# Two blocks: retention, gated LRU, state-space mixing, feed-forward layers, routed experts

A Trainium2 kernel in raw Bass, and a series of changes to it. Each change is traced through the code, then its result is given.

The sync engine streams weight units of 4096 columns through six ring slots; `slot_full` tells the PE that a unit has landed, and `slot_used` tells the sync engine that a slot may be loaded again. Dense matmul results rotate through PSUM banks 0 to 5, with one `bank_full` and one `bank_read` semaphore per bank, while bank 6 takes the norm sums and bank 7 the modulation values. ACT evaluates the table functions and copies out of PSUM, DVE does the elementwise work, and named semaphores in `s` order the engines and, through `settle`, an engine behind itself. The expert part loops over rounds, turns and two pairs per turn: a gather into banks 2 and 3, gate and up matmuls, an output matmul into banks 4 and 5, and a scatter through banks 6 and 7 that DVE adds into `macc`. The PE, ACT and DVE run the same loop counts and meet through counts computed from `pair` and `turns`.

## The inputs

The reference program's inputs, by name, type and shape:

~~~text
x: float32 [1, 256, 1024]
ret_w_in: float32 [1, 1024, 6144]
ret_w_out: float32 [1, 2048, 1024]
lru_w_in: float32 [1, 1024, 3072]
lru_conv_w: float32 [1, 4, 1536]
lru_conv_b: float32 [1, 1536]
lru_gate_w: float32 [1, 2, 6, 256, 256]
lru_gate_b: float32 [1, 2, 6, 256]
lru_a_param: float32 [1, 1536]
lru_w_out: float32 [1, 1536, 1024]
norm_g: float32 [2, 4, 1024]
ffn_w_in: float32 [2, 1024, 5632]
ffn_w_out: float32 [2, 2816, 1024]
c_2: float32 [1, 1024]
ctx_2: float32 [1, 256, 1024]
c_ctx_2: float32 [1024]
w_mod_2: float32 [1, 1024, 6144]
b_mod_2: float32 [1, 6144]
norm1_2: float32 [1, 1024]
w_in_2: float32 [1, 1024, 3616]
conv_w_2: float32 [1, 5, 2048]
conv_b_2: float32 [1, 2048]
dt_bias_2: float32 [1, 2, 16]
a_log_2: float32 [1, 2, 16]
d_skip_2: float32 [1, 16]
ssd_norm_2: float32 [1, 1024]
w_four_2: float32 [1, 4, 128, 128]
w_out_2: float32 [1, 1536, 1024]
norm2_2: float32 [1, 1024]
w_rg_2: float32 [1, 1024, 4]
b_rg_2: float32 [1, 4]
w_re_2: float32 [1, 4, 1024, 8]
b_re_2: float32 [1, 4, 8]
w_eg_2: float32 [1, 32, 1024, 512]
w_eu_2: float32 [1, 32, 1024, 512]
w_ed_2: float32 [1, 32, 512, 1024]
final_norm_2: float32 [1024]
~~~

## The kernel

This version passes the check below. Parts that the changes do not touch are left out, as marked.

~~~python
from contextlib import ExitStack
import numpy as np
import concourse.bass as bass
from concourse import mybir
F32 = mybir.dt.float32
I32 = mybir.dt.int32
ALU = mybir.AluOpType
ACT = mybir.ActivationFunctionType
AX_X = mybir.AxisListType.X
P = 128
T = 256
D = 1024
KD = D // P
EPS = 1e-6
HEADS, DK, DV = 4, 256, 512
KV = HEADS * DV // P
LW = 1536
KL = LW // P
LCONV = 4
LPAD = LCONV - 1
FF = 2816
KF = FF // P
SH, SP_, SG_, SN = 16, 64, 4, 128
KX, KB = D // P, SG_ * SN // P
CONV = 5
CPAD = CONV // 2
ND = 2 * SH
FG = 4
NG, NJ, FE = 4, 8, 512
NE = NG * NJ
KE = FE // P
CAP = 64
UNIT = 4096
BPU = UNIT // P
RING = 6
ROT = 6
STAT, MODB = 6, 7
_VEC = [("norm_g", 8 * KD), ("lconv_w", LCONV * KL), ("lconv_b", KL), ("lgate_b", 2 * KL), ("a_param", KL),
# ... lines 39 to 45 left out
NVEC = _n
STREAM = [("mod", 0, 2), ("ret_q", 0, 2), ("ret_k", 0, 2), ("ret_g", 0, 4), ("ret_v", 0, 4), ("ret_out", 0, 4),
# ... lines 48 to 56 left out
DENSE = _n
EXPERT_UNITS = 3 * NE
BODY = 12
TILE, _seq = {}, []
def _tiles(name, n):
    _seq.extend((name, i) for i in range(n))
# ... lines 63 to 78 left out
TURN_LAG = 3
# ... lines 80 to 113 left out
def two_blocks(nc, a, out):
    ctx = ExitStack()
    with ctx:
        def sb(name, shape, dt=F32):
            return ctx.enter_context(nc.sbuf_tensor(name, shape, dt))
        def sem(name):
            return ctx.enter_context(nc.semaphore(name))
        ps = ctx.enter_context(nc.psum_tensor("ps", [P, 8, 512], F32))
        ring = [sb(f"ring{s}", [P, UNIT]) for s in range(RING)]
        X = sb("X", [P, KD, T])
# ... lines 124 to 139 left out
        HM = sb("HM", [P, 2 * KD, T])
        SQ = sb("SQ", [P, KD, T])
        work = sb("work", [P, 13888])
        H, M = HM[:, 0:KD, :], HM[:, KD:2 * KD, :]
# ... lines 144 to 146 left out
        def cut(v, *dims):
            if len(dims) == 1:
                return v
            if len(dims) == 2:
                return v.rearrange("p (a b) -> p a b", b=dims[1])
            return v.rearrange("p (a b c) -> p a b c", b=dims[1], c=dims[2])
        def at(off, *dims, of=None):
            return cut((work if of is None else of)[:, off:off + int(np.prod(dims))], *dims)
        def col(name, i=0, n=1, rows=P):
            return vec[0:rows, VOFF[name][0] + i:VOFF[name][0] + i + n]
        q, k, v, sg = at(0, HEADS * 2, T), at(2048, HEADS * 2, T), at(4096, 2, HEADS * DV), at(8192, KV, T)
# ... lines 158 to 168 left out
        lr_tail = at(12324, KL - KD, T)
        sp8, nsp8 = small[:, 96:96 + KL], small[:, 108:108 + KL]
        lsp = at(120, 3, KL, of=small)
        def r_tiles(i, n=1):
            return M[:, i:i + n, :] if i < KD else lr_tail[:, i - KD:i - KD + n, :]
        hcat = cut(flat_hm, KD, 2 * T)
        pad3 = at(0, 3, 2, T + 2 * CPAD)
        conv2 = at(1024, 2, 2, T, of=flat_sq)
        wctx = act2[:, :, 0:T]
        ctxT = at(1560, KD, T)
        xs_lat, b_lat, c_lat = at(1560, KX, T), at(3608, KB, T), at(4632, KB, T)
        xs_tok, b_tok = at(5656, 4, D), at(9752, 2, KB * P)
        mix = at(10776, KX + FG, T)
        h0 = at(0, SG_, 512, of=flat_sq)
        dtx, dta, dtb, dtc = (flat_sq[0:ND, 512 * i:512 * i + 512] for i in range(4))
        scr = flat_cst[0:ND, 2048:2560]
# ... lines 185 to 209 left out
        bank_full = [sem(f"bank_full{i}") for i in range(ROT)]
        bank_read = [sem(f"bank_read{i}") for i in range(ROT)]
        s = {n: sem(n) for n in (
            "ld_x", "ld_vec", "ld_glob", "ld_ret", "ld_ssd", "ld_ctx", "ld_wdt", "ld_wfour", "ld_route",
            "ones_set", "csil_ready", "sq_ready", "stats_full", "rstd_ready", "h_ready", "x_ready", "rope_done",
            "on_ready", "omv_ready", "ors_ready", "pads_zero", "uc_ready", "lsp_dve", "lsp_act", "a_ready",
            "th_ready", "lsq_arg", "lsq_ready", "go_ready", "mod_full", "mod_ready", "conv_ready", "wt_ready",
            "dt_dve", "dt_act", "dt_ready", "tok6_ready", "xw_ready", "ea_ready", "dec_ready",
            "m_ready", "even_head", "y_ready", "exp_arg", "exp_ready", "msk_ready", "route_ready", "moe_init",
            "eq_ready", "sel_ready", "gath_full", "xg_ready", "sc_full", "sc_free", "gu_full", "gs_ready",
            "hx_ready", "y_full", "yp_ready", "out_done", "dve_step", "act_step")}
        def bank(t):
            return ps[:, t % ROT, :]
        def await_room(pe, t):
            if t >= ROT:
                pe.wait_ge(bank_read[t % ROT], t // ROT)
        def await_full(eng, t):
            eng.wait_ge(bank_full[t % ROT], t // ROT + 1)
        def await_read(eng, t):
            eng.wait_ge(bank_read[t % ROT], t // ROT + 1)
        NORMS = [("h", 0), ("x", 0), ("h", 1), ("x", 1), ("h", 2), ("x", 2), ("h", 3), ("x", 3), ("h", 4), ("h", 5),
                 ("h", 6), ("h", 7), ("h", 8)]
        def await_norm(eng, n):
            kind, i = NORMS[n]
            eng.wait_ge(s["h_ready"] if kind == "h" else s["x_ready"], (KD if kind == "h" else 4) * (i + 1))
        block = ctx.enter_context(nc.Block())
        @block.sync
        def _(sp):
            sp.dma_start(vec[:, :], a["vec"]).then_inc(s["ld_vec"], 16)
            sp.dma_start(X[:, :, :], a["x"]).then_inc(s["ld_x"], 16)
            for u in range(DENSE):
                if u >= RING:
                    sp.wait_ge(slot_used[u % RING], u // RING)
                sp.dma_start(ring[u % RING][:, :], a["dense"][u]).then_inc(slot_full[u % RING], 16)
            def expert_round(r):
                with sp.Fori(0, EXPERT_UNITS // BODY) as b:
                    for j in range(BODY):
                        u = DENSE + j
                        sp.wait_ge(slot_used[u % RING], b * (BODY // RING) + r * (EXPERT_UNITS // RING) + u // RING)
                        sp.dma_start(ring[u % RING][:, :], a["experts"][bass.ds(b * BODY + j, 1)]
                                     .rearrange("u p n -> (u p) n")).then_inc(slot_full[u % RING], 16)
            expert_round(0)
            sp.wait_ge(s["route_ready"], 1)
# ... lines 253 to 260 left out
        def _(pool):
# ... lines 262 to 269 left out
            pool.dma_start(ctxT, a["ctx"]).then_inc(s["ld_ctx"], 16)
            pool.wait_ge(s["tok6_ready"], 1)
            pool.dma_start(wfour, a["wfour"]).then_inc(s["ld_wfour"], 16)
            pool.wait_ge(s["y_ready"], KX)
            pool.dma_start(wroute, a["wroute"]).then_inc(s["ld_route"], 16)
        @block.tensor
        def _(pe):
            left = []
            def weights(name, i):
                u = UNIT_AT[name, i]
                pe.wait_ge(slot_full[u % RING], 16 * (u // RING + 1))
                if u:
                    left.append(slot_used[(u - 1) % RING])
                return ring[u % RING]
            def mm(o, l, r, start, stop, inc=None):
                i = pe.matmul(o, l, r, start=start, stop=stop)
                if left:
                    assert inc is None
                    i.then_inc(left.pop(), 1)
                elif inc is not None:
                    i.then_inc(inc, 1)
# ... lines 291 to 304 left out
            def modulation(i):
                w = weights("mod", i)
                if i == 0:
                    pe.wait_ge(s["csil_ready"], 1)
                for m in range(4):
                    for c in range(KD):
                        b = m * KD + c
                        mm(ps[:, MODB, (4 * i + m) * 2:(4 * i + m) * 2 + 2], w[:, b * P:(b + 1) * P], csil[:, c, :],
                           c == 0, c == KD - 1, s["mod_full"] if m == 3 and c == KD - 1 else None)
            def norm_sums(squares):
                for j in range(4):
                    squares(j)
                    for c in (2 * j, 2 * j + 1):
                        mm(ps[:, STAT, 0:T], ones[:, :], SQ[:, c, :], c == 0, c == KD - 1,
                           s["stats_full"] if c == KD - 1 else None)
            def squares_of_input(i):
                return lambda j: pe.wait_ge(s["sq_ready"], 4 * i + j + 1)
            def squares_of_tiles(name):
                return lambda j: await_read(pe, TILE[name, j])
            def h_tiles(i):
                return lambda c: pe.wait_ge(s["h_ready"], KD * i + c + 1)
            def turned(t, srcs, last=True):
                for n, src in enumerate(srcs):
                    i = pe.transpose(bank(t)[:, n * P:(n + 1) * P], src, ident[:, :])
                i.then_inc(bank_full[t % ROT], 1)
# ... lines 330 to 344 left out
            def scores(h):
                t = TILE[f"s{h}", 0]
                await_room(pe, t)
                pe.wait_ge(s["rope_done"], 4 + h + 1)
                for c in range(2):
                    mm(bank(t)[:, 0:T], k[:, 2 * h + c, 0:P], q[:, 2 * h + c, :], c == 0, c == 1)
                for c in range(2):
                    mm(bank(t)[:, T:T + P], k[:, 2 * h + c, P:T], q[:, 2 * h + c, P:T], c == 0, c == 1,
                       bank_full[t % ROT] if c == 1 else None)
            def values(h):
                await_read(pe, TILE[f"s{h}", 0])
                await_read(pe, TILE["v", 2 * h + 1])
                t0, t1 = TILE[f"o{h}", 0], TILE[f"o{h}", 1]
                await_room(pe, t0)
                mm(bank(t0), sT[:, h % 2, 0:P], v[:, 0, h * DV:(h + 1) * DV], True, True, bank_full[t0 % ROT])
                await_room(pe, t1)
                mm(bank(t1), sT[:, h % 2, P:T], v[:, 0, h * DV:(h + 1) * DV], True, False)
                mm(bank(t1), sT[:, h % 2, T:T + P], v[:, 1, h * DV:(h + 1) * DV], False, True, bank_full[t1 % ROT])
            def turn_head(h):
                for tau in range(2):
                    t = TILE[f"t{h}", tau]
                    await_room(pe, t)
                    await_read(pe, TILE[f"o{h}", tau])
                    turned(t, [on[:, (2 * h + tau) % 4, c * P:(c + 1) * P] for c in range(4)])
# ... lines 369 to 380 left out
            def ffn(layer, i):
                gemm(f"ffn_in{layer}", f"ffn_in{layer}", 2 * KF, KD, lambda c: H[:, c, :], h_tiles(i))
                gemm(f"ffn_out{layer}", f"ffn_out{layer}", KD, KF, lambda c: hidden[:, c, :],
                     lambda c: await_read(pe, TILE[f"ffn_in{layer}", c // 2 * 2 + 1]))
# ... lines 385 to 404 left out
            modulation(7)
            gemm("lru_out", "lru_out", KD, KL, lambda c: li[:, c, :], lambda c: pe.wait_ge(s["go_ready"], c // 4 + 1))
            modulation(8)
            norm_sums(squares_of_tiles("lru_out"))
# ... lines 409 to 416 left out
            def turn(m):
                pe.wait_ge(s["wt_ready"], m + 1)
                t = TILE["turn", m]
                await_room(pe, t)
                blocks = [wctx[:, m % 2, 0:P], wctx[:, m % 2, P:T]]
                if m < KX:
                    blocks += [xs_lat[:, m, 0:P], xs_lat[:, m, P:T]]
                turned(t, blocks)
# ... lines 425 to 445 left out
            await_room(pe, t)
            pe.wait_ge(s["dt_ready"], 1)
            for n, src in enumerate((a_lat[:, 0:P], a_lat[:, P:T], dtx[:, T:T + P], dtx[:, T + P:2 * T],
                                     dtx[:, 0:P], dtx[:, P:T])):
                i = pe.transpose(bank(t)[:, n * ND:(n + 1) * ND], src, ident[0:ND, 0:ND])
            i.then_inc(bank_full[t % ROT], 1)
            pe.wait_ge(s["xw_ready"], 4)
            await_read(pe, TILE["turn", KX + KB - 1])
            await_read(pe, TILE["turn", KX + KB - 2])
            for g in range(SG_):
                t = TILE["state", g]
                await_room(pe, t)
                for d in range(2):
                    for tau in range(2):
                        mm(bank(t)[:, d * 256:(d + 1) * 256], b_tok[:, tau, g * P:(g + 1) * P],
                           xw[:, 2 * d + tau, g * 256:(g + 1) * 256], tau == 0, tau == 1,
                           bank_full[t % ROT] if d == 1 and tau == 1 else None)
            pe.wait_ge(s["wt_ready"], KX + 2 * KB)
            for kind, i in head_order():
                if kind == "cb":
# ... lines 466 to 477 left out
                else:
# ... lines 479 to 481 left out
                    if i == 0:
                        await_read(pe, TILE["state", 2])
                        await_read(pe, TILE["state", 3])
                    pe.wait_ge(s["m_ready"], i + 1)
                    rows = slice((i % 2) * SP_, (i % 2 + 1) * SP_)
                    xh = [xs_tok[:, 2 + j, i * SP_:(i + 1) * SP_] for j in range(2)]
# ... lines 488 to 543 left out
            for j in range(4):
                await_read(pe, TILE["t_tok", j])
            pe.wait_ge(s["route_ready"], 1)
            pe.wait_ge(s["moe_init"], 1)
            n_rounds = pe.value_load(rounds[0:1, 0:1], min_val=1, max_val=T // CAP)
            def scatter(use0, n0, par):
                for part in range(4):
                    pe.wait_ge(s["sc_free"], use0 + (n0 + part + 1))
                    for m in range(2):
                        c = 2 * part + m
                        i = pe.matmul(ps[:, 6 + (n0 + part) % 2, m * T:(m + 1) * T], yp[:, c * P:(c + 1) * P],
                                      SGt[:, par, :], start=True, stop=True)
                    i.then_inc(s["sc_full"], 1)
            with pe.Fori(0, n_rounds) as r:
                with pe.Fori(0, EXPERT_UNITS // BODY) as b:
                    turns = r * (EXPERT_UNITS // BODY) + b
                    for par in range(2):
                        pair = turns * 2 + par
                        def expert_weights(j):
                            u = DENSE + 6 * par + j
                            pe.wait_ge(slot_full[u % RING], turns * (16 * BODY // RING) + 16 * (u // RING + 1))
                            left.append(slot_used[(u - 1) % RING])
                            return ring[u % RING]
                        pe.wait_ge(s["sel_ready"], pair + 1)
                        pe.wait_ge(s["xg_ready"], pair * 2)
                        for c in range(KD):
                            for tau in range(2):
                                i = pe.matmul(ps[:, 2 + c // 4, (c % 4) * P:(c % 4 + 1) * P],
                                              t_tok[:, tau, c * P:(c + 1) * P], S2[:, par, tau * P:(tau + 1) * P],
                                              start=tau == 0, stop=tau == 1)
                        i.then_inc(s["gath_full"], 1)
                        pe.wait_ge(s["sc_free"], turns * 10 + (5 * par + 1))
                        for tau in range(2):
                            i = pe.transpose(ps[:, 6 + 5 * par % 2, tau * P:(tau + 1) * P],
                                             SGb[:, par, tau * P:(tau + 1) * P], ident[:, :])
                        i.then_inc(s["sc_full"], 1)
                        pe.wait_ge(s["yp_ready"], pair)
                        scatter(turns * 10, 5 * par + 1, 1 - par)
                        pe.wait_ge(s["xg_ready"], pair * 2 + 2)
                        for e in range(2):
                            for up in range(2):
                                w = expert_weights(2 * e + up)
                                for m in range(KE):
# ... lines 587 to 591 left out
                        for e in range(2):
                            pe.wait_ge(s["hx_ready"], pair * 2 + (e + 1))
                            w = expert_weights(4 + e)
                            for c in range(KE):
                                for half in range(2):
                                    mm(ps[e * CAP:(e + 1) * CAP, 4 + half, :], hx[:, e, c * CAP:(c + 1) * CAP],
                                       w[:, c * D + half * 512:c * D + (half + 1) * 512], c == 0, c == KE - 1,
                                       s["y_full"] if e == 1 and c == KE - 1 and half == 1 else None)
            pe.wait_ge(s["yp_ready"], n_rounds * (NE // 2))
            scatter(n_rounds * (5 * NE // 2), 0, 1)
            norm_sums(squares_of_input(8))
        @block.scalar
        def _(act):
            steps = [0]
            def fn(o, i, f, inc=None, **kw):
                x = act.activation(o, i, f, **kw)
                if inc is not None:
                    x.then_inc(inc, 1)
                return x
            def settle(x):
                x.then_inc(s["act_step"], 1)
                steps[0] += 1
                act.wait_ge(s["act_step"], steps[0])
            def read(t, o, f=ACT.Copy, cols=512, **kw):
                await_full(act, t)
                fn(o, bank(t)[:, 0:cols], f, bank_read[t % ROT], **kw)
            def pairs(v, j):
                return v[:, 2 * j:2 * j + 2, :].rearrange("p a b -> p (a b)")
            def squares(src, ready):
                for j in range(4):
                    ready(j)
                    fn(pairs(SQ, j), pairs(src, j), ACT.Square, s["sq_ready"])
            def inv_rms(n):
                act.wait_ge(s["stats_full"], n + 1)
                if n:
                    await_norm(act, n - 1)
                settle(fn(lnb[:, :], ps[:, STAT, 0:T], ACT.Ln, scale=1.0 / D, bias=col("eps")))
                fn(rstd[:, :], lnb[:, :], ACT.Exp, s["rstd_ready"], scale=-0.5)
            def mixer_out(name):
                for j in range(4):
                    t = TILE[name, j]
                    await_full(act, t)
                    fn(pairs(M, j), bank(t), ACT.Copy)
                    fn(pairs(SQ, j), bank(t), ACT.Square, bank_read[t % ROT])
            def x_after(i):
                return lambda j: act.wait_ge(s["x_ready"], 4 * i + j + 1)
# ... lines 638 to 659 left out
            def ffn(layer):
                for j in range(KF // 2):
                    tg, tu = TILE[f"ffn_in{layer}", 2 * j], TILE[f"ffn_in{layer}", 2 * j + 1]
                    if j >= 2:
                        await_read(act, tu - 4)
                    read(tg, act2[:, j % 2, :], ACT.Silu)
                mixer_out(f"ffn_out{layer}")
# ... lines 667 to 671 left out
            for j in range(KL // 2):
                t = TILE["lru_u", j]
                await_full(act, t)
                fn(upad[:, 2 * j:2 * j + 2, LPAD:], cut(bank(t), 2, T), ACT.Copy, bank_read[t % ROT])
            for j in range(KL // 2):
                read(TILE["lru_y", j], pairs(gy, j), ACT.Gelu_apprx_tanh)
            for n in range(KL // 2):
                for gate in range(2):
                    t = TILE["lru_gate", 2 * n + gate]
                    await_full(act, t)
                    for m in range(2):
                        i = 2 * n + m
# ... lines 684 to 687 left out
            for n in range(3):
                for i in range(4 * n, 4 * n + 4):
                    if i == 0:
                        await_read(act, TILE["lru_gate", KL - 1])
                        await_read(act, TILE["lru_gate", KL - 2])
                    fn(la[:, i, :], r_tiles(i)[:, 0, :], ACT.Exp, s["a_ready"] if i % 4 == 3 else None,
                       scale=nsp8[:, i:i + 1])
            for n in range(3):
                act.wait_ge(s["a_ready"], n + 1)
                for i in range(4 * n, 4 * n + 4):
                    fn(r_tiles(i)[:, 0, :], r_tiles(i)[:, 0, :], ACT.Tanh, s["th_ready"] if i % 4 == 3 else None,
                       scale=sp8[:, i:i + 1])
            for n in range(3):
                act.wait_ge(s["lsq_arg"], n + 1)
                u4 = uc[:, 4 * n:4 * n + 4, :].rearrange("p a b -> p (a b)")
                fn(u4, u4, ACT.Sqrt, s["lsq_ready"])
            mixer_out("lru_out")
# ... lines 705 to 715 left out
            def padded(m):
                t = TILE["ssd_in", m]
                await_full(act, t)
                if m >= 3:
                    act.wait_ge(s["conv_ready"], m - 2)
                if m < KX + KB:
                    fn(pad3[:, m % 3, :, CPAD:CPAD + T], cut(bank(t), 2, T), ACT.Copy, bank_read[t % ROT])
                else:
                    fn(pad3[:, m % 3, 1, CPAD:CPAD + T], bank(t)[:, 0:T], ACT.Copy, bank_read[t % ROT])
            def silu_tile(m):
                act.wait_ge(s["conv_ready"], m + 1)
                o = xs_lat[:, m, :] if m < KX else b_lat[:, m - KX, :] if m < KX + KB else c_lat[:, m - KX - KB, :]
                if m < KX + KB:
                    fn(wctx[:, m % 2, :], conv2[:, m % 2, 0, :], ACT.Silu)
                fn(o, conv2[:, m % 2, 1, :], ACT.Silu, s["wt_ready"])
            def turned_tile(m):
                t = TILE["turn", m]
                await_full(act, t)
                if m < KX:
                    fn(xs_tok[:, :, m * P:(m + 1) * P], cut(bank(t), 4, P), ACT.Copy, bank_read[t % ROT])
                else:
                    g = m - KX
                    fn(b_tok[:, :, g * P:(g + 1) * P], cut(bank(t)[:, 0:T], 2, P), ACT.Copy, bank_read[t % ROT])
# ... lines 739 to 750 left out
            for j in range(4):
                read(TILE["ssd_z", j], pairs(mix, j), ACT.Silu)
            for j in range(2):
                read(TILE["ssd_f", j], pairs(mix, 4 + j))
            act.wait_ge(s["dt_dve"], 1)
            fn(dtb, dtb, ACT.Exp, s["dt_act"], scale=-1.0)
            fn(elog, col("a_log", rows=ND), ACT.Exp, s["dt_act"])
            act.wait_ge(s["dt_dve"], 2)
            fn(dta, dtc, ACT.Ln, s["dt_act"])
            act.wait_ge(s["dt_dve"], 3)
            fn(dtc[:, 0:T], dtc[:, 0:T], ACT.Exp, s["dt_act"])
            for g in range(SG_):
                read(TILE["state", g], h0[:, g, :])
            act.wait_ge(s["tok6_ready"], 1)
            for h in range(SH):
                t = TILE["row", h]
                await_full(act, t)
                if h >= 2:
                    act.wait_ge(s["m_ready"], h - 1)
                fn(act2[:, h % 2, :], bank(t), ACT.Exp, s["ea_ready"])
                await_read(act, t)
                if h >= 2:
                    if h % 2 == 0:
                        act.wait_ge(s["even_head"], h // 2)
                    else:
                        await_full(act, TILE["y", (h - 2) // 2])
                dm, rm = decm[:, h % 2], rmask[:, h % 2]
                for j in range(2):
                    mid = T - j * P
                    fn(dm[:, j, 0:mid], rm[:, j, 0:mid], ACT.Exp, bias=nega[:, j, h:h + 1])
                    fn(dm[:, j, mid:384], rm[:, j, mid:384], ACT.Exp, s["dec_ready"] if j == 1 else None,
                       bias=nega[:, j, SH + h:SH + h + 1])
            squares(xs_lat, lambda j: act.wait_ge(s["y_ready"], KX))
            def fourier(g):
                t = TILE["dft", 3 * g]
                read(t, zz[:, g % 2, :])
                read(t + 1, spec[:, g % 2, :], cols=T)
                read(t + 2, mix[:, KX + g, :], cols=T)
# ... lines 789 to 803 left out
            with act.Fori(0, n_rounds) as r:
                with act.Fori(0, EXPERT_UNITS // BODY) as b:
                    for par in range(2):
                        pair = r * (NE // 2) + b * 2 + par
                        act.wait_ge(s["gath_full"], pair + 1)
                        for half in range(2):
                            fn(xg[:, 4 * half:4 * half + 4, :].rearrange("p a b -> p (a b)"), ps[:, 2 + half, :], ACT.Copy,
                               s["xg_ready"])
                        for e in range(2):
                            act.wait_ge(s["gu_full"], pair * 2 + (e + 1))
                            fn(gs[:, e, :], ps[:, e, 0:KE * CAP], ACT.Silu, s["gs_ready"])
                        act.wait_ge(s["y_full"], pair + 1)
                        fn(yp, ps[:, 4:6, :].rearrange("p a b -> p (a b)"), ACT.Copy, s["yp_ready"])
            squares(X, x_after(4))
            inv_rms(12)
        @block.vector
        def _(dve):
            steps = [0]
            def settle(x):
                x.then_inc(s["dve_step"], 1)
                steps[0] += 1
                dve.wait_ge(s["dve_step"], steps[0])
            def tt(o, x, y, op, inc=None):
                i = dve.tensor_tensor(out=o, in0=x, in1=y, op=op)
                if inc is not None:
                    i.then_inc(inc, 1)
                return i
            def ts(o, x, s1, op0, s2=None, op1=None, inc=None):
                i = dve.tensor_scalar(o, x, s1, s2, op0, op1) if op1 is not None else dve.tensor_scalar(o, x, s1, None, op0)
                if inc is not None:
                    i.then_inc(inc, 1)
                return i
            def stt(o, x, sc, y, op0, op1, inc=None):
                i = dve.scalar_tensor_tensor(out=o, in0=x, scalar=sc, in1=y, op0=op0, op1=op1)
                if inc is not None:
                    i.then_inc(inc, 1)
                return i
            MUL, ADD, SUB, MAX, EQ = ALU.mult, ALU.add, ALU.subtract, ALU.max, ALU.is_equal
# ... lines 842 to 850 left out
            def normed(n, src, dst, gain, shift=None):
                dve.wait_ge(s["rstd_ready"], n + 1)
                for c in range(KD):
                    if shift is None:
                        stt(dst(c), src(c), gain(c), rstd[:, :], MUL, MUL, s["h_ready"])
                    else:
                        settle(stt(dst(c), src(c), gain(c), rstd[:, :], MUL, MUL))
                        ts(dst(c), dst(c), shift(c), ADD, inc=s["h_ready"])
            def add_normed(n, gain):
                dve.wait_ge(s["rstd_ready"], n + 1)
                for j in range(4):
                    for c in (2 * j, 2 * j + 1):
                        i = stt(M[:, c, :], M[:, c, :], gain(c), rstd[:, :], MUL, MUL)
                    settle(i)
                    x2 = X[:, 2 * j:2 * j + 2, :]
                    tt(x2, x2, M[:, 2 * j:2 * j + 2, :], ADD, s["x_ready"])
            def gain_of(i):
                return lambda c: col("norm_g", i * KD + c)
# ... lines 869 to 880 left out
            ts(nsp8, sp8, -1.0, MUL, inc=s["lsp_dve"])
            dve.wait_ge(s["ld_ret"], 16)
            for kind, dst in (("q", q), ("k", k)):
                for h in range(HEADS):
                    t = TILE[kind, h]
                    await_full(dve, t)
                    if t > TILE["q", 0]:
                        dve.wait_ge(s["rope_done"], t - TILE["q", 0])
                    tt(rope_tmp[:, 0, :], bank(t), rcos, MUL)
                    i = tt(rope_tmp[:, 1, :], bank(t), rsin, MUL, bank_read[t % ROT])
                    await_read(dve, t)
                    tt(dst[:, 2 * h, :], rope_tmp[:, 0, 0:T], rope_tmp[:, 1, T:2 * T], SUB)
                    tt(dst[:, 2 * h + 1, :], rope_tmp[:, 0, T:2 * T], rope_tmp[:, 1, 0:T], ADD, s["rope_done"])
            def decayed(h):
                t = TILE[f"s{h}", 0]
                await_full(dve, t)
                tt(sT[:, h % 2, :], bank(t)[:, 0:384], decay[:, h, :], MUL, bank_read[t % ROT])
            def head_norm(h):
                for tau in range(2):
                    j, t = 2 * h + tau, TILE[f"o{h}", tau]
                    await_full(dve, t)
                    settle(dve.bn_stats(ost[:, j, :], bank(t)))
                    dve.bn_aggr(omv[:, j, :], ost[:, j, :]).then_inc(s["omv_ready"], 1)
# ... lines 904 to 907 left out
            def gated(h):
                for tau in range(2):
                    t = TILE[f"t{h}", tau]
                    await_full(dve, t)
                    if h == 0:
                        for j in range(8):
                            await_read(dve, TILE["g", j])
                    g4 = sg[:, 4 * h:4 * h + 4, tau * P:(tau + 1) * P]
                    tt(g4, g4, cut(bank(t), 4, P), MUL, bank_read[t % ROT])
# ... lines 917 to 921 left out
            def ffn(layer):
                for j in range(KF // 2):
                    tg, tu = TILE[f"ffn_in{layer}", 2 * j], TILE[f"ffn_in{layer}", 2 * j + 1]
                    await_read(dve, tg)
                    await_full(dve, tu)
                    tt(hidden[:, 2 * j:2 * j + 2, :], cut(act2[:, j % 2, :], 2, T), cut(bank(tu), 2, T), MUL,
                       bank_read[tu % ROT])
            ffn(0)
            add_normed(3, gain_of(3))
            normed(4, lambda c: X[:, c, :], lambda c: H[:, c, :], gain_of(4))
            await_full(dve, TILE["ffn_out0", 3])
            dve.memset(upad[:, :, 0:LPAD], 0.0).then_inc(s["pads_zero"], 1)
            for i in range(KL):
# ... lines 935 to 937 left out
                for kk in range(1, LCONV):
                    x = stt(uc[:, i, :], upad[:, i, kk:kk + T], wk[kk], uc[:, i, :], MUL, ADD,
                            s["uc_ready"] if kk == LCONV - 1 else None)
                    if kk < LCONV - 1:
                        settle(x)
            def four(v, n):
                return v[:, 4 * n:4 * n + 4, :]
            await_read(dve, TILE["lru_gate", KL - 1])
            dve.wait_ge(s["uc_ready"], KL)
            for n in range(3):
                x = tt(four(li, n), four(li, n), four(uc, n), MUL)
            settle(x)
            for n in range(3):
                dve.wait_ge(s["a_ready"], n + 1)
                settle(tt(four(uc, n), four(la, n), four(la, n), MUL))
                dve.wait_ge(s["th_ready"], n + 1)
                stt(four(uc, n), four(uc, n), 1.0, r_tiles(4 * n, 4), ADD, MUL, s["lsq_arg"])
            for n in range(3):
                dve.wait_ge(s["lsq_ready"], n + 1)
# ... lines 957 to 980 left out
            dve.memset(pad3[:, :, :, CPAD + T:], 0.0).then_inc(s["pads_zero"], 1)
            def conv(m):
                lo = 0 if m < KX + KB else 1
                await_read(dve, TILE["ssd_in", m])
                if m >= 2:
                    dve.wait_ge(s["wt_ready"], m - 1)
                o = conv2[:, m % 2, lo:2, :]
                src = [pad3[:, m % 3, lo:2, kk:kk + T] for kk in range(CONV)]
                settle(ts(o, src[0], col("conv_w", m), MUL, col("conv_b", m), ADD))
                for kk in range(1, CONV):
                    x = stt(o, src[kk], col("conv_w", kk * 16 + m), o, MUL, ADD,
                            s["conv_ready"] if kk == CONV - 1 else None)
                    if kk < CONV - 1:
                        settle(x)
            for m in range(KX + KB):
                conv(m)
            t = TILE["ssd_dt", 0]
            await_full(dve, t)
            ts(dtx, bank(t)[0:ND, :], col("dt_bias", rows=ND), ADD, inc=bank_read[t % ROT])
            for m in range(KX + KB, KX + 2 * KB):
                conv(m)
            await_read(dve, t)
            dve.wait_ge(s["wt_ready"], KX + 2 * KB)
            stt(dtb, dtx, -1.0, dtx, MUL, MAX, s["dt_dve"])
            dve.wait_ge(s["dt_act"], 2)
            ts(dtc, dtb, 1.0, ADD, inc=s["dt_dve"])
            dve.wait_ge(s["dt_act"], 3)
            log1p_end(dtb, dtc, dta, dtx, scr)
            settle(ts(sneg, elog, -1.0, MUL))
            dve.memset(dtb, 1.0)
            settle(ts(dta, scr, sneg, MUL))
# ... lines 1012 to 1021 left out
            ts(dtc[:, 0:T], dtc[:, 0:T], stot, SUB, -1.0, MUL, inc=s["dt_dve"])
            dve.wait_ge(s["dt_act"], 4)
            tt(dtx[:, 0:T], dtc[:, 0:T], scr[:, 0:T], MUL)
            ts(dtx[:, T:2 * T], scr[:, T:2 * T], 1.0, MUL, inc=s["dt_ready"])
            t = TILE["dt_tok", 0]
            await_full(dve, t)
            dve.tensor_copy(tok6[:, :, :].rearrange("p a b -> p (a b)"), bank(t)[:, 0:6 * ND]).then_inc(bank_read[t % ROT], 1)
            await_read(dve, t)
            ts(nega[:, :, :], tok6[:, 0:2, :], -1.0, MUL, inc=s["tok6_ready"])
            for m in range(KX):
                await_read(dve, TILE["turn", m])
            await_full(dve, TILE["ssd_f", 1])
            for d in range(2):
                for tau in range(2):
                    w16 = tok6[:, 4 + tau, d * SH:(d + 1) * SH].unsqueeze(2).to_broadcast([P, SH, SP_])
                    tt(cut(xw[:, 2 * d + tau, :], SH, SP_), cut(xs_tok[:, tau, :], SH, SP_), w16, MUL, s["xw_ready"])
            def y_out(pair):
                t = TILE["y", pair]
                await_full(dve, t)
                yx = xs_lat[:, pair, :]
                stt(yx, yx, col("d_skip", pair), bank(t)[:, 0:T], MUL, ADD, bank_read[t % ROT])
# ... lines 1043 to 1047 left out
            dve.wait_ge(s["ld_ssd"], 16)
            await_full(dve, TILE["state", SG_ - 1])
            for h in range(SH):
                if h % 4 == 0:
                    t = TILE["cb", h // 4]
                    await_full(dve, t)
                    if h:
                        dve.wait_ge(s["m_ready"], h)
                    bk = bank(t)
                    dve.tensor_copy(cbx[:, 0, 0:T], bk[:, 0:T])
                    dve.tensor_copy(cbx[:, 0, T:384], bk[:, 0:P])
                    dve.tensor_copy(cbx[:, 1, 0:P], bk[:, T + P:2 * T])
                    dve.tensor_copy(cbx[:, 1, P:384], bk[:, T:2 * T]).then_inc(bank_read[t % ROT], 1)
                    await_read(dve, t)
                t = TILE["row", h]
                dve.wait_ge(s["ea_ready"], h + 1)
                for j in range(2):
                    tt(rmask[:, h % 2, j, :], bank(t)[:, j * P:j * P + 384], smask[:, j, :], ADD,
                       bank_read[t % ROT] if j == 1 else None)
                cg = c_lat[:, h // 4:h // 4 + 1, :].to_broadcast([P, 2, T])
                if h >= 2:
                    if h % 2 == 0:
                        dve.wait_ge(s["even_head"], h // 2)
                    else:
                        await_full(dve, TILE["y", (h - 2) // 2])
                tt(cut(ce[:, h % 2, :], 2, T), cut(act2[:, h % 2, :], 2, T), cg, MUL)
                dve.wait_ge(s["dec_ready"], h + 1)
                dm = decm[:, h % 2]
                for j in range(2):
# ... lines 1077 to 1084 left out
            for j in range(4):
                t = TILE["mix_out", j]
                await_full(dve, t)
                for m in range(2):
                    c = 2 * j + m
                    stt(X[:, c, :], bank(t)[:, m * T:(m + 1) * T], mod[:, 2 * KD + c, 0:1], X[:, c, :], MUL, ADD,
                        bank_read[t % ROT] if m == 1 else None)
            normed(11, lambda c: X[:, c, :], lambda c: H[:, c, :], lambda c: coef[:, 2, c:c + 1],
                   lambda c: mod[:, 3 * KD + c, 0:1])
            dve.memset(macc[:, :, :], 0.0)
            dve.memset(yp, 0.0).then_inc(s["sc_free"], 1)
            dve.memset(SGt[:, 1, :], 0.0).then_inc(s["sc_free"], 1)
            t = TILE["route", 0]
            await_full(dve, t)
            bias = col("b_route", 0, NG + NE).unsqueeze(1).to_broadcast([P, 2, NG + NE])
            tt(logits[:, :, :], cut(bank(t)[:, 0:128], 2, 64)[:, :, 0:NG + NE], bias, ADD, bank_read[t % ROT])
            await_read(dve, t)
            def wide(x, n):
                return x.unsqueeze(2).to_broadcast([P, 2, n])
            def reduce(o, x, op):
                return dve.tensor_reduce(o, x, AX_X, op)
            def first_max(o, x, top, tmp, n):
                settle(reduce(top, x, MAX))
                settle(tt(o, x, wide(top, n), EQ))
                settle(tt(o, o, col("desc", NJ - n, n).unsqueeze(1).to_broadcast([P, 2, n]), MUL))
                settle(reduce(tmp, o, MAX))
                settle(tt(o, o, wide(tmp, n), EQ))
            def r2(i):
                return rt[:, i, 0:2]
            def r2n(i, n):
                return cut(rt[:, i, 0:2 * n], 2, n)
# ... lines 1116 to 1150 left out
            t = TILE["route", 1]
            await_full(dve, t)
            dve.wait_ge(s["msk_ready"], 1)
            settle(stt(pos1[:, :, :], cut(bank(t)[:, 0:2 * NE], 2, NE), 1.0, msk[:, :, :], ADD, MUL))
# ... lines 1155 to 1169 left out
            def scatter_add(use0, n0):
                for part in range(4):
                    dve.wait_ge(s["sc_full"], use0 + (n0 + part + 1))
                    m2 = macc[:, 2 * part:2 * part + 2, :]
                    tt(m2, m2, cut(ps[:, 6 + (n0 + part) % 2, :], 2, T), ADD, s["sc_free"])
            with dve.Fori(0, n_rounds) as r:
                with dve.Fori(0, EXPERT_UNITS // BODY) as b:
                    turns = r * (EXPERT_UNITS // BODY) + b
                    for par in range(2):
# ... lines 1179 to 1182 left out
                        tt(cut(S2[:, par, :], 4, CAP), iota4, pc, EQ, s["eq_ready"])
                        dve.wait_ge(s["eq_ready"], pair + 1)
                        tt(cut(SGb[:, par, :], 4, CAP), cut(S2[:, par, :], 4, CAP), gc, MUL, s["sel_ready"])
                        dve.wait_ge(s["sc_full"], turns * 10 + (5 * par + 1))
                        dve.tensor_copy(SGt[:, par, :], ps[:, 6 + 5 * par % 2, 0:T]).then_inc(s["sc_free"], 1)
                        scatter_add(turns * 10, 5 * par + 1)
                        for e in range(2):
                            dve.wait_ge(s["gs_ready"], pair * 2 + (e + 1))
                            tt(hx[:, e, :], gs[:, e, :], ps[:, e, KE * CAP:2 * KE * CAP], MUL, s["hx_ready"])
                dve.wait_ge(s["hx_ready"], r * NE + NE)
                ts(posP.rearrange("p a b -> p (a b)"), posP.rearrange("p a b -> p (a b)"), float(CAP), SUB,
                   inc=s["moe_init"])
                dve.wait_ge(s["moe_init"], r + 2)
            scatter_add(n_rounds * (5 * NE // 2), 0)
            dve.wait_ge(s["sc_free"], n_rounds * (5 * NE // 2) + 6)
            for c in range(KD):
                stt(X[:, c, :], macc[:, c, :], mod[:, 5 * KD + c, 0:1], X[:, c, :], MUL, ADD,
                    s["x_ready"] if c % 2 == 1 else None)
            normed(12, lambda c: X[:, c, :], lambda c: H[:, c, :], lambda c: col("final", c))
def _units(x):
    n = -(-x.shape[1] // UNIT)
    if n * UNIT != x.shape[1]:
        x = np.concatenate([x, np.zeros((P, n * UNIT - x.shape[1]), x.dtype)], 1)
    return x.reshape(P, n, UNIT).transpose(1, 0, 2)
def _blocks(w, tiles=None):
    kt, mt = w.shape[0] // P, w.shape[1] // P
    x = w.reshape(kt, P, mt, P).transpose(1, 2, 0, 3)
    if tiles is not None:
        x = x[:, tiles]
    return _units(x.reshape(P, -1))
def _rows(w):
    return w.reshape(-1, P, w.shape[1]).transpose(1, 0, 2)
def _cols(x):
    return np.moveaxis(x.reshape(*x.shape[:-1], -1, P), -1, 0).reshape(P, -1)
def _constants():
# ... lines 1218 to 1222 left out
    ret[:, 0:512] = np.tile(np.cos(ang), 2)
    ret[:, 512:1024] = np.tile(np.sin(ang), 2)
# ... lines 1225 to 1243 left out
    glob = np.concatenate([np.tile(np.arange(CAP, dtype=f), (P, 1)), np.eye(P, dtype=f),
                           np.triu(np.ones((P, P), f), 1)], 1)
    return ret, ssd, glob
def _layout(i):
# ... lines 1248 to 1282 left out
    vec = np.zeros((P, NVEC), np.float32)
    def put(name, x, rows=P):
        off, n = VOFF[name]
        vec[0:rows, off:off + n] = x
# ... lines 1287 to 1314 left out
def kernel(**inputs):
# ... lines 1316 to 1319 left out
    dram = {n[3:]: nc.dram_tensor(n, x.shape, F32, kind="ExternalInput").ap() for n, x in arrays.items()}
    out = nc.dram_tensor("out", (P, KD, T), F32, kind="ExternalOutput").ap()
# ... lines 1322 to 1325 left out
~~~

## The check

Each version is built for the chip and then run in the instruction-level simulator with its race detector on. The run must end, and the outputs must be finite and agree with the reference within bounds. A version can fail by a data race (a PSUM bank conflict among them), a semaphore race, a deadlock, NaN or inf, wrong values, a read of memory that it has not written, or a refusal by the build. The simulator fills memory that was never written with NaN and refuses most reads of bytes that still belong to an earlier tile.

## Change 1, to the kernel above

~~~diff
--- before.py
+++ after.py
@@ -214,7 +214,7 @@
             "ones_set", "csil_ready", "sq_ready", "stats_full", "rstd_ready", "h_ready", "x_ready", "rope_done",
             "on_ready", "omv_ready", "ors_ready", "pads_zero", "uc_ready", "lsp_dve", "lsp_act", "a_ready",
             "th_ready", "lsq_arg", "lsq_ready", "go_ready", "mod_full", "mod_ready", "conv_ready", "wt_ready",
-            "dt_dve", "dt_act", "dt_ready", "tok6_ready", "xw_ready", "ea_ready", "dec_ready",
+            "dt_dve", "dt_act", "dt_ready", "tok6_ready", "xw_ready", "rm_ready", "ea_ready", "dec_ready",
             "m_ready", "even_head", "y_ready", "exp_arg", "exp_ready", "msk_ready", "route_ready", "moe_init",
             "eq_ready", "sel_ready", "gath_full", "xg_ready", "sc_full", "sc_free", "gu_full", "gs_ready",
             "hx_ready", "y_full", "yp_ready", "out_done", "dve_step", "act_step")}
@@ -768,7 +768,7 @@
                 if h >= 2:
                     act.wait_ge(s["m_ready"], h - 1)
                 fn(act2[:, h % 2, :], bank(t), ACT.Exp, s["ea_ready"])
-                await_read(act, t)
+                act.wait_ge(s["rm_ready"], h + 1)
                 if h >= 2:
                     if h % 2 == 0:
                         act.wait_ge(s["even_head"], h // 2)
@@ -777,7 +777,8 @@
                 dm, rm = decm[:, h % 2], rmask[:, h % 2]
                 for j in range(2):
                     mid = T - j * P
-                    fn(dm[:, j, 0:mid], rm[:, j, 0:mid], ACT.Exp, bias=nega[:, j, h:h + 1])
+                    fn(dm[:, j, 0:mid], rm[:, j, 0:mid], ACT.Exp, bank_read[t % ROT] if j == 0 else None,
+                       bias=nega[:, j, h:h + 1])
                     fn(dm[:, j, mid:384], rm[:, j, mid:384], ACT.Exp, s["dec_ready"] if j == 1 else None,
                        bias=nega[:, j, SH + h:SH + h + 1])
             squares(xs_lat, lambda j: act.wait_ge(s["y_ready"], KX))
@@ -1060,10 +1061,11 @@
                     dve.tensor_copy(cbx[:, 1, P:384], bk[:, T:2 * T]).then_inc(bank_read[t % ROT], 1)
                     await_read(dve, t)
                 t = TILE["row", h]
-                dve.wait_ge(s["ea_ready"], h + 1)
+                await_full(dve, t)
                 for j in range(2):
                     tt(rmask[:, h % 2, j, :], bank(t)[:, j * P:j * P + 384], smask[:, j, :], ADD,
-                       bank_read[t % ROT] if j == 1 else None)
+                       s["rm_ready"] if j == 1 else None)
+                dve.wait_ge(s["ea_ready"], h + 1)
                 cg = c_lat[:, h // 4:h // 4 + 1, :].to_broadcast([P, 2, T])
                 if h >= 2:
                     if h % 2 == 0:
~~~

The change lets DVE write rmask once the row bank is full, hands rmask to ACT through rm_ready, and moves the row tile's bank_read increment to ACT's first decay Exp. Two things are to be checked: whether ACT's Exp into act2 and DVE's add into rmask may both read one row bank without an order between them, and whether bank_read rises only after both engines' reads are finished.

For head 0, ACT runs `await_full(act, t)` and then `fn(act2[:, h % 2, :], bank(t), ACT.Exp, s["ea_ready"])`, which reads all 512 columns of the row bank. DVE now runs `await_full(dve, t)` and adds `bank(t)[:, j * P:j * P + 384]` into `rmask`. Both waits name the same `bank_full` count, so one PE increment frees both engines. DVE's wait for `ea_ready` at h + 1 stands behind the adds and no longer covers them.

`bank_read` comes once per row tile, from the decay Exp with j == 0. That Exp waits for `rm_ready` at h + 1, raised by DVE's second add, and follows the `act2` Exp in ACT's strict FIFO queue, so this count covers both readers.

The two reads themselves stay unordered, on one bank and all 128 partitions. The Trainium skill's page "PSUM — Partial Sum Buffer" states that two engines on one bank and quadrant collide, reads against reads included. DVE's first add into `rmask` conflicts with ACT's Exp into `act2`.

Verdict: it fails with a data race.

Result: the version failed with a data race.

~~~text
PsumBankConflict: PSUM bank conflict (core 0): DVE READ(ps) and the earlier Activation READ(ps) both use PSUM bank 1, partitions 0-31, and nothing orders them: the earlier instruction is Activation instruction #267 and engine DVE is only synchronized with Activation instructions through #262. Two engines may not access one 2048-byte PSUM bank within the same 32-partition quadrant at the same time, reads included and whether or not their bytes overlap (here partitions 0-127 on Activation and 0-127 on DVE): the bank is one single-ported RAM per partition and the hardware does not arbitrate. On trn2 the NEFF runs to completion and NRT reports TRAINIUM_NC_ERROR_TYPE_PSUM_COLLISION (NRT_EXEC_COMPLETED_WITH_ERR, code 1004), a colliding read can return corrupted data and a colliding Activation or DVE write is mostly dropped; measured for every pairing of a PE write, an Activation read or write and a DVE read or write in one block, clean across quadrants and across banks. Order the two with a semaphore wait, or put them on different banks. (neuron-cc's scheduler fences such pairs, in a pass concourse does not run; Tile serializes the accesses to each PSUM bank.)
[cut]
~~~

## Change 2, to the kernel above

~~~diff
--- before.py
+++ after.py
@@ -562,10 +562,9 @@
                         def expert_weights(j):
                             u = DENSE + 6 * par + j
                             pe.wait_ge(slot_full[u % RING], turns * (16 * BODY // RING) + 16 * (u // RING + 1))
-                            left.append(slot_used[(u - 1) % RING])
+                            left.append(slot_used[(u - 2) % RING])
                             return ring[u % RING]
                         pe.wait_ge(s["sel_ready"], pair + 1)
-                        pe.wait_ge(s["xg_ready"], pair * 2)
                         for c in range(KD):
                             for tau in range(2):
                                 i = pe.matmul(ps[:, 2 + c // 4, (c % 4) * P:(c % 4 + 1) * P],
~~~

The change makes each expert unit's first matmul release the slot two units back instead of one, and drops the PE's wait on xg_ready before the gather. Two things are to be checked: whether every ring slot is reloaded only after the last matmul that reads its unit, with all slot_used counts reached, and whether ACT has read banks 2 and 3 before the next gather writes them.

The first matmul of expert unit u raises the slot of unit u - 2, and the sync engine loads unit v after the release of v - 6. That release comes from unit v - 4, or from v - 5 where a dense unit gives it, and both are loaded earlier, so no circle forms. Matmuls complete in program order (the Trainium skill, "TensorE: Matmul & The Clock Gate"), so each raise follows all reads of its unit.

One slot gains a count: unit DENSE - 2 is released by unit DENSE - 1 and again by unit DENSE. Unit DENSE + 4 needs only the first of the two; for a later v in that slot the count runs one ahead. The sync engine has by then passed the wait of v - 1, which needs the release of v - 7 by the first matmul of v - 5, behind the last matmul of v - 6. The slot is free.

ACT's two copies of pair p bring `xg_ready` to 2p + 2. The PE waits for `pair * 2 + 2` before pair p's gate and up matmuls, ahead of the next gather, whose dropped wait asked for that same number. At pair 0 it asked for 0.

Verdict: it passes the check.

Result: the version passed the check.

## Change 3, to the kernel above

~~~diff
--- before.py
+++ after.py
@@ -565,7 +565,6 @@
                             left.append(slot_used[(u - 1) % RING])
                             return ring[u % RING]
                         pe.wait_ge(s["sel_ready"], pair + 1)
-                        pe.wait_ge(s["xg_ready"], pair * 2)
                         for c in range(KD):
                             for tau in range(2):
                                 i = pe.matmul(ps[:, 2 + c // 4, (c % 4) * P:(c % 4 + 1) * P],
~~~

The change removes the PE's wait on xg_ready for pair * 2 that stood before each pair's gather matmuls. Two things are to be checked: whether ACT's copies of banks 2 and 3 into xg for one pair are finished before the next pair's gather writes those banks, and whether the first pair's gather finds banks 2 and 3 already read by their users before the loop.

For pair p, ACT waits for `gath_full` at p + 1 and copies `ps[:, 2 + half, :]` for two halves, each copy raising `xg_ready`; the count is then 2p + 2. In the PE's pass for p, `pe.wait_ge(s["xg_ready"], pair * 2 + 2)` stands behind the scatter and ahead of `expert_weights`. Matmuls start in program order, so those of the gather for p + 1 come behind that wait. The deleted line would have asked for 2(p + 1), a count already reached. `pair = turns * 2 + par` grows by one from `par` 0 to `par` 1 and from one turn or round to the next, so the seams of the loops are covered too.

For pair 0 the deleted threshold was 0, which every semaphore meets from the start, so that line ordered nothing there. The guards of the first write remain: `await_read` on the four `t_tok` tiles, `route_ready`, `moe_init`, and `sel_ready` at 1. DVE raises `sel_ready` behind its own finished reads of both route tiles.

Verdict: it passes the check.

Result: the version passed the check.

## Change 4, to the kernel above

This one passes the check and is taken as given; a later change starts from it.

~~~diff
--- before.py
+++ after.py
@@ -623,9 +623,9 @@
                     fn(pairs(SQ, j), pairs(src, j), ACT.Square, s["sq_ready"])
             def inv_rms(n):
                 act.wait_ge(s["stats_full"], n + 1)
+                settle(fn(lnb[:, :], ps[:, STAT, 0:T], ACT.Ln, scale=1.0 / D, bias=col("eps")))
                 if n:
                     await_norm(act, n - 1)
-                settle(fn(lnb[:, :], ps[:, STAT, 0:T], ACT.Ln, scale=1.0 / D, bias=col("eps")))
                 fn(rstd[:, :], lnb[:, :], ACT.Exp, s["rstd_ready"], scale=-0.5)
             def mixer_out(name):
                 for j in range(4):
@@ -693,7 +693,6 @@
                     fn(la[:, i, :], r_tiles(i)[:, 0, :], ACT.Exp, s["a_ready"] if i % 4 == 3 else None,
                        scale=nsp8[:, i:i + 1])
             for n in range(3):
-                act.wait_ge(s["a_ready"], n + 1)
                 for i in range(4 * n, 4 * n + 4):
                     fn(r_tiles(i)[:, 0, :], r_tiles(i)[:, 0, :], ACT.Tanh, s["th_ready"] if i % 4 == 3 else None,
                        scale=sp8[:, i:i + 1])
~~~

## Change 5, to the kernel above

~~~diff
--- before.py
+++ after.py
@@ -577,7 +577,7 @@
                             i = pe.transpose(ps[:, 6 + 5 * par % 2, tau * P:(tau + 1) * P],
                                              SGb[:, par, tau * P:(tau + 1) * P], ident[:, :])
                         i.then_inc(s["sc_full"], 1)
-                        pe.wait_ge(s["yp_ready"], pair)
+                        pe.wait_ge(s["yp_ready"], pair + 1)
                         scatter(turns * 10, 5 * par + 1, 1 - par)
                         pe.wait_ge(s["xg_ready"], pair * 2 + 2)
                         for e in range(2):
@@ -597,7 +597,7 @@
                                     mm(ps[e * CAP:(e + 1) * CAP, 4 + half, :], hx[:, e, c * CAP:(c + 1) * CAP],
                                        w[:, c * D + half * 512:c * D + (half + 1) * 512], c == 0, c == KE - 1,
                                        s["y_full"] if e == 1 and c == KE - 1 and half == 1 else None)
-            pe.wait_ge(s["yp_ready"], n_rounds * (NE // 2))
+            pe.wait_ge(s["yp_ready"], n_rounds * (NE // 2) + 1)
             scatter(n_rounds * (5 * NE // 2), 0, 1)
             norm_sums(squares_of_input(8))
         @block.scalar
@@ -1092,7 +1092,8 @@
             normed(11, lambda c: X[:, c, :], lambda c: H[:, c, :], lambda c: coef[:, 2, c:c + 1],
                    lambda c: mod[:, 3 * KD + c, 0:1])
             dve.memset(macc[:, :, :], 0.0)
-            dve.memset(yp, 0.0).then_inc(s["sc_free"], 1)
+            dve.memset(yp, 0.0).then_inc(s["yp_ready"], 1)
+            dve.memset(SGt[:, 0, :], 0.0).then_inc(s["sc_free"], 1)
             dve.memset(SGt[:, 1, :], 0.0).then_inc(s["sc_free"], 1)
             t = TILE["route", 0]
             await_full(dve, t)
~~~

The change makes the memset of yp count on yp_ready, raises the PE's yp_ready waits by one, and adds a memset of SGt[:, 0, :] that counts on sc_free. Two things are to be checked: whether each yp_ready count that scatter awaits stands for the yp contents it reads, and whether the sc_free counts still order the memsets of SGt and later PSUM reads before their users.

`yp_ready` rises once from DVE's memset of `yp` and once per pair from ACT's Copy into `yp`. In pair p the PE waits for p + 1: the memset and the copies of pairs 0 to p - 1, the contents this scatter reads, zeros for p = 0. ACT's copy of pair p cannot supply the count early, because it waits for `y_full` at p + 1, which the PE raises behind scatter p. After the loop the wait asks for 16 copies per round plus the memset.

`sc_free` still begins with two counts, now from the memsets of `SGt` planes 0 and 1. Use m of banks 6 and 7 waits for m + 1, so the reads of uses 0 to m - 2 are finished, the last of them on the same bank. The first scatter is use 1 and waits for 2, behind plane 1's memset. DVE's copy into plane 0 follows `sc_full` at 1, raised by a transpose that waited for plane 0's memset. The total, 2 + 80 * n_rounds + 4, meets the last wait.

Verdict: it passes the check.

Result: the version passed the check.

## Change 6, on top of change 4

~~~diff
--- before.py
+++ after.py
@@ -173,7 +173,7 @@
             return M[:, i:i + n, :] if i < KD else lr_tail[:, i - KD:i - KD + n, :]
         hcat = cut(flat_hm, KD, 2 * T)
         pad3 = at(0, 3, 2, T + 2 * CPAD)
-        conv2 = at(1024, 2, 2, T, of=flat_sq)
+        conv2 = at(0, 2, 2, T, of=flat_sq)
         wctx = act2[:, :, 0:T]
         ctxT = at(1560, KD, T)
         xs_lat, b_lat, c_lat = at(1560, KX, T), at(3608, KB, T), at(4632, KB, T)
@@ -214,7 +214,7 @@
             "ones_set", "csil_ready", "sq_ready", "stats_full", "rstd_ready", "h_ready", "x_ready", "rope_done",
             "on_ready", "omv_ready", "ors_ready", "pads_zero", "uc_ready", "lsp_dve", "lsp_act", "a_ready",
             "th_ready", "lsq_arg", "lsq_ready", "go_ready", "mod_full", "mod_ready", "conv_ready", "wt_ready",
-            "dt_dve", "dt_act", "dt_ready", "tok6_ready", "xw_ready", "ea_ready", "dec_ready",
+            "dt_dve", "dt_act", "dt_ready", "tok6_ready", "xw_ready", "rm_ready", "ea_ready", "dec_ready",
             "m_ready", "even_head", "y_ready", "exp_arg", "exp_ready", "msk_ready", "route_ready", "moe_init",
             "eq_ready", "sel_ready", "gath_full", "xg_ready", "sc_full", "sc_free", "gu_full", "gs_ready",
             "hx_ready", "y_full", "yp_ready", "out_done", "dve_step", "act_step")}
@@ -767,7 +767,7 @@
                 if h >= 2:
                     act.wait_ge(s["m_ready"], h - 1)
                 fn(act2[:, h % 2, :], bank(t), ACT.Exp, s["ea_ready"])
-                await_read(act, t)
+                act.wait_ge(s["rm_ready"], h + 1)
                 if h >= 2:
                     if h % 2 == 0:
                         act.wait_ge(s["even_head"], h // 2)
@@ -776,7 +776,8 @@
                 dm, rm = decm[:, h % 2], rmask[:, h % 2]
                 for j in range(2):
                     mid = T - j * P
-                    fn(dm[:, j, 0:mid], rm[:, j, 0:mid], ACT.Exp, bias=nega[:, j, h:h + 1])
+                    fn(dm[:, j, 0:mid], rm[:, j, 0:mid], ACT.Exp, bank_read[t % ROT] if j == 0 else None,
+                       bias=nega[:, j, h:h + 1])
                     fn(dm[:, j, mid:384], rm[:, j, mid:384], ACT.Exp, s["dec_ready"] if j == 1 else None,
                        bias=nega[:, j, SH + h:SH + h + 1])
             squares(xs_lat, lambda j: act.wait_ge(s["y_ready"], KX))
@@ -883,8 +884,6 @@
                 for h in range(HEADS):
                     t = TILE[kind, h]
                     await_full(dve, t)
-                    if t > TILE["q", 0]:
-                        dve.wait_ge(s["rope_done"], t - TILE["q", 0])
                     tt(rope_tmp[:, 0, :], bank(t), rcos, MUL)
                     i = tt(rope_tmp[:, 1, :], bank(t), rsin, MUL, bank_read[t % ROT])
                     await_read(dve, t)
@@ -944,8 +943,7 @@
             await_read(dve, TILE["lru_gate", KL - 1])
             dve.wait_ge(s["uc_ready"], KL)
             for n in range(3):
-                x = tt(four(li, n), four(li, n), four(uc, n), MUL)
-            settle(x)
+                tt(four(li, n), four(li, n), four(uc, n), MUL)
             for n in range(3):
                 dve.wait_ge(s["a_ready"], n + 1)
                 settle(tt(four(uc, n), four(la, n), four(la, n), MUL))
@@ -991,15 +989,13 @@
                             s["conv_ready"] if kk == CONV - 1 else None)
                     if kk < CONV - 1:
                         settle(x)
-            for m in range(KX + KB):
+            for m in range(KX + 2 * KB):
                 conv(m)
             t = TILE["ssd_dt", 0]
             await_full(dve, t)
+            dve.wait_ge(s["wt_ready"], KX + 2 * KB)
             ts(dtx, bank(t)[0:ND, :], col("dt_bias", rows=ND), ADD, inc=bank_read[t % ROT])
-            for m in range(KX + KB, KX + 2 * KB):
-                conv(m)
             await_read(dve, t)
-            dve.wait_ge(s["wt_ready"], KX + 2 * KB)
             stt(dtb, dtx, -1.0, dtx, MUL, MAX, s["dt_dve"])
             dve.wait_ge(s["dt_act"], 2)
             ts(dtc, dtb, 1.0, ADD, inc=s["dt_dve"])
@@ -1050,8 +1046,6 @@
                 if h % 4 == 0:
                     t = TILE["cb", h // 4]
                     await_full(dve, t)
-                    if h:
-                        dve.wait_ge(s["m_ready"], h)
                     bk = bank(t)
                     dve.tensor_copy(cbx[:, 0, 0:T], bk[:, 0:T])
                     dve.tensor_copy(cbx[:, 0, T:384], bk[:, 0:P])
@@ -1059,10 +1053,11 @@
                     dve.tensor_copy(cbx[:, 1, P:384], bk[:, T:2 * T]).then_inc(bank_read[t % ROT], 1)
                     await_read(dve, t)
                 t = TILE["row", h]
-                dve.wait_ge(s["ea_ready"], h + 1)
+                await_full(dve, t)
                 for j in range(2):
                     tt(rmask[:, h % 2, j, :], bank(t)[:, j * P:j * P + 384], smask[:, j, :], ADD,
-                       bank_read[t % ROT] if j == 1 else None)
+                       s["rm_ready"] if j == 1 else None)
+                dve.wait_ge(s["ea_ready"], h + 1)
                 cg = c_lat[:, h // 4:h // 4 + 1, :].to_broadcast([P, 2, T])
                 if h >= 2:
                     if h % 2 == 0:
~~~

The change moves conv2 to the start of flat_sq, runs every conv before the dtx read, reorders the row-bank reads through rm_ready, and drops several DVE waits on its own work. Two things are to be checked: whether the PE can fill every remaining ssd_in tile while the ssd_dt bank stays unread, and whether conv2's new columns hold nothing live while it is in use.

`ts(dtx, ...)`, the read that returns the ssd_dt bank, now stands behind `conv` for m = 0 to 15. The distance between those tiles is not printed, and DVE runs the rope loop earlier. `conv2` takes columns 0 to 1023 of `flat_sq`, shared with `dtx` and `dta`; `dtx` is first written behind `wt_ready` at 16, ACT's last Silu read of `conv2`, so these stay apart.

In the rope loop, `await_read(dve, t)` covers head 0's two mults. SUB then reads `rope_tmp[:, 0, 0:T]` and `rope_tmp[:, 1, T:2 * T]`, and ADD reads the other halves and raises `rope_done` to 1. Head 1 now waits only for `bank_full`, the PE's own fill, and its first mult writes `rope_tmp[:, 0, :]`. No wait stands for SUB, so this overwrite is a race.

On a chip VectorE's strict FIFO, with the whole ADD between, has already streamed SUB's inputs; the check's rule is broken. The row bank's ACT and DVE reads are unordered too, but lie later.

Verdict: it fails with a data race.

Result: the version failed with a data race.

~~~text
RaceCondition: Single-core race (core 0)
WRITE(HM) without proper synchronization with prior op READ(HM) which is DVE instruction #25, but this WRITE is only synchronized with DVE instructions through #24.
Prior Instruction I-5313 : DVE TensorTensor wait:S[bank_read0]>=1 out=[dt.float32@work_set:[[13888, 128], [1, 256]]] in=[dt.float32@HM_set+2048:[[4096, 128], [1, 256]], dt.float32@HM_set+2816:[[4096, 128], [1, 256]]] op=AluOpType.subtract 
Current Instruction I-5316 : DVE TensorTensor wait:S[bank_full1]>=1 out=[dt.float32@HM_set+2048:[[4096, 128], [1, 512]]] in=[dt.float32@ps_set+512:[[4096, 128], [1, 512]], dt.float32@cst_set:[[2560, 128], [1, 512]]] op=AluOpType.mult 
~~~
